# A change to a kernel

A Trainium2 kernel in raw Bass. Each change is traced through the code before it is run; then its result is given, and at the end why.

## The inputs

From the reference program:

~~~python
D_MODEL = 2048
BATCH = 1
SEQ = 512
DEPTH = 1
PLE_DIM = 256
D_FF = 4 * D_MODEL
MIX_WIDTH = D_MODEL
HG_WIDTH = MIX_WIDTH // 2
HG_HEAD_DIM = 128
HG_HEADS = HG_WIDTH // HG_HEAD_DIM
GLA_WIDTH = MIX_WIDTH - HG_WIDTH
GLA_HEADS = 4
GLA_DV = GLA_WIDTH // GLA_HEADS
GLA_DK = GLA_DV // 2
GLA_KEY_WIDTH = GLA_HEADS * GLA_DK
GLA_GATE_RANK = 16
GLA_GATE_NORM = 16.0
CONV_WIDTH = 4
CHUNK = 64
EPS = 1e-6
SPLIT_POINTS = (
    HG_WIDTH,
    2 * HG_WIDTH,
    3 * HG_WIDTH,
    4 * HG_WIDTH,
    4 * HG_WIDTH + GLA_KEY_WIDTH,
    4 * HG_WIDTH + 2 * GLA_KEY_WIDTH,
    4 * HG_WIDTH + 2 * GLA_KEY_WIDTH + GLA_WIDTH,
    4 * HG_WIDTH + 2 * GLA_KEY_WIDTH + 2 * GLA_WIDTH,
)
IN_WIDTH = 4 * HG_WIDTH + 2 * GLA_KEY_WIDTH + 2 * GLA_WIDTH + GLA_GATE_RANK
CONV_CH = 2 * GLA_KEY_WIDTH + GLA_WIDTH
kernel_name = "hgrn2_gla_parallel_hybrid"
_drawn_inputs = setup_inputs
def setup_inputs(seed: int = 0) -> dict:
    key = jax.random.key(seed)
    ks = jax.random.split(key, 24)
    f32 = jnp.float32
    def nrm(k, shape, scale):
        return jax.random.normal(k, shape, f32) * scale
    def gain(k, shape):
        return 1.0 + 0.02 * jax.random.normal(k, shape, f32)
    return {
        "x": nrm(ks[0], (BATCH, SEQ, D_MODEL), 1.0),
        "p": nrm(ks[1], (DEPTH, BATCH, SEQ, PLE_DIM), 1.0),
        "g_mix": gain(ks[2], (DEPTH, D_MODEL)),
        "w_in": nrm(ks[3], (DEPTH, D_MODEL, IN_WIDTH), D_MODEL ** -0.5),
        "lb_logits": nrm(ks[4], (DEPTH, HG_WIDTH), 1.0),
        "g_hg_norm": gain(ks[5], (DEPTH, HG_WIDTH)),
        "conv_w": nrm(ks[6], (DEPTH, CONV_WIDTH, CONV_CH), CONV_WIDTH ** -0.5),
        "w_gla_gate": nrm(ks[7], (DEPTH, GLA_GATE_RANK, GLA_KEY_WIDTH), GLA_GATE_RANK ** -0.5),
        "b_gla_gate": nrm(ks[8], (DEPTH, GLA_KEY_WIDTH), 0.1),
        "g_gla_norm": gain(ks[9], (DEPTH, GLA_WIDTH)),
        "w_out": nrm(ks[10], (DEPTH, MIX_WIDTH, D_MODEL), MIX_WIDTH ** -0.5),
        "g_mlp": gain(ks[11], (DEPTH, D_MODEL)),
        "w_up": nrm(ks[12], (DEPTH, D_MODEL, D_FF), D_MODEL ** -0.5),
        "w_down": nrm(ks[13], (DEPTH, D_FF, D_MODEL), D_FF ** -0.5),
        "g_ple": gain(ks[14], (DEPTH, D_MODEL)),
        "w_pg": nrm(ks[15], (DEPTH, D_MODEL, D_MODEL), D_MODEL ** -0.5),
        "w_pp": nrm(ks[16], (DEPTH, PLE_DIM, D_MODEL), PLE_DIM ** -0.5),
        "g_final": gain(ks[17], (D_MODEL,)),
    }
def setup_inputs(seed=0):
    import zlib
    import numpy as np
    out = dict(_drawn_inputs(seed))
    spreads = {}
    factors = {'g_mix': 2.698,
     'g_hg_norm': 88.39,
     'w_gla_gate': 4.88,
     'b_gla_gate': 41.476,
     'g_gla_norm': 93.001,
     'g_mlp': 11.916,
     'g_ple': 200.0,
     'g_final': 22.337,
     'p': 8.0,
     'w_pg': 8.0,
     'w_pp': 8.0}
    for name, (base, spread) in spreads.items():
        noise = np.random.default_rng([zlib.crc32(name.encode()), seed]).standard_normal(out[name].shape)
        drawn = base * np.exp(spread * noise) if base else spread * noise
        out[name] = __import__('jax').numpy.asarray(drawn.astype(out[name].dtype))
    for name, factor in factors.items():
        out[name] = (out[name] * factor).astype(out[name].dtype)
    return out
~~~

## The kernel

This version passes the check below. Parts that the changes do not touch are left out, as marked.

~~~python
import math
from contextlib import ExitStack
import concourse.bass as bass
from concourse import mybir
F32 = mybir.dt.float32
F32R = mybir.dt.float32r
BF16 = mybir.dt.bfloat16
U8 = mybir.dt.uint8
ALU = mybir.AluOpType
ACT = mybir.ActivationFunctionType
ds = bass.ds
P = 128
S = 512
NT = S // P
D = 2048
KT = D // P
# ... lines 17 to 23 left out
FF = 4 * D
PLE = 256
EPS = 1e-6
GATE_NORM = 16.0
CONV = 4
LEVELS = 7
EXP_MAX = 85.0
# ... lines 31 to 38 stand in the diff
COL_GV = COL_GK + GLA_KW
COL_GR = COL_GV + GLA_W
COL_CODE = IN_W - P
HG_UNITS, GLA_UNITS = 4, 6
U_HG = 0
U_CODE = U_HG + HG_UNITS * HG_HEADS
U_GLA = U_CODE + 1
U_OUT = U_GLA + GLA_UNITS * GLA_HEADS
# ... lines 47 to 53 left out
OUT_QUADS = KT // 4
# ... lines 55 to 66 left out
V_CONV, V_MIX, V_MLP, V_PLE, V_FINAL = 0, 64, 80, 96, 112
W_HG, W_GLA, W_LB, W_BG = 0, 8, 16, 24
N_VEC2 = 28
# ... lines 70 to 72 left out
LEVEL_AT = [(3, 0), (3, 256), (4, 0), (4, 256), (5, 0), (5, 256), (6, 0)]
class Head:
# ... lines 75 to 89 left out
    def unit(self, j):
        return Unit(U_GLA + j, GLA_UNITS, self.h) if self.gla else Unit(U_HG + j, HG_UNITS, self.h)
class Unit:
    def __init__(self, first, per=0, i=0):
        self.first, self.per, self.i = first, per, i
        self.u = first + per * i
        self.slot = first % 2
        self.turn = first // 2 + per // 2 * i
    def next(self):
        return Unit(self.first + 1, self.per, self.i)
def build(nc, x, p, g_mix, w_in, lb_logits, g_hg_norm, conv_w, w_gla_gate, b_gla_gate, g_gla_norm,
# ... lines 101 to 104 left out
    w_in_k = w_in[0].rearrange("(k q) n -> q k n", q=P)
# ... lines 106 to 112 left out
    with ctx:
        def sb(name, shape, dt=F32, stack=None):
            return (stack or ctx).enter_context(nc.sbuf_tensor(name, shape, dt))
        def sem(name):
            return ctx.enter_context(nc.semaphore(name))
# ... lines 118 to 122 left out
        w_raw = sb("w_raw", [P, 2, D])
        w_hi = sb("w_hi", [P, 2, D], F32R)
        w_lo = sb("w_lo", [P, 2, D], F32R)
        ident = sb("ident", [P, P])
        ones = sb("ones", [P, P])
        vec1 = sb("vec1", [P, P])
        vec2 = sb("vec2", [P, N_VEC2])
# ... lines 130 to 136 left out
        x_sum = sb("x_sum", [P, NT * NT])
        x_rs = sb("x_rs", [P, 3, NT])
        rs_u = sb("rs_u", [P, S])
# ... lines 140 to 145 left out
        x_in = y[:, :, :].rearrange("q (t c) s -> q t (c s)", t=NT)
# ... lines 147 to 150 left out
        zv = mx("zv", [P, 2, S])
# ... lines 152 to 163 left out
        A = mx("A", [P, NT * S])
# ... lines 165 to 167 left out
        x_square = zg[:, 0, :]
        x_rs_diag = norm[:, 2, :]
        rows1 = norm[:, 0, 0:P]
        rows2 = norm[:, 1, 0:P]
# ... lines 172 to 174 left out
        def at(name, offset, shape, dt=F32):
            return nc.alloc_sbuf_tensor_at(name, shape, dt, offset=offset)
        h = at("h", region1 + KT * D, [P, KT, S])
        region2 = region1 + 2 * KT * D
        araw = at("araw", region1, [P, 4, S])
        ring = at("ring", region1 + 4 * D, [P, 3, D])
        sums = at("sums", region2 + 2 * D, [P, 4, HALF])
        stage = at("stage", region2 + 4 * D, [P, PRODUCTS, 2, HALF], F32R)
        mix_squares = at("mix_squares", region2 + 12 * D, [P, S])
        tok = at("tok", region2 + 13 * D, [P, 3, NT])
        rs_neg = at("rs_neg", region2 + 13 * D + 64, [P, NT])
        rs_mlp = at("rs_mlp", region2 + 13 * D + 128, [P, 2, NT])
# ... lines 187 to 190 left out
        gate_e = at("gate_e", region0 + 16 * D, [P, NT, S])
        gate_inv = at("gate_inv", region0 + 20 * D, [P, 2, S])
        pp = at("pp", region0 + 22 * D, [P, NT, S])
        g_out = at("g_out", region0 + 26 * D, [P, D])
        squares = at("squares", region0 + 30 * D, [P, S])
        p_in = at("p_in", region0 + 32 * D, [P, NT, PLE])
        pp_raw = at("pp_raw", region0 + 34 * D, [P, 2, S])
        p_hi = at("p_hi", region0 + 36 * D, [P, 2, S], F32R)
        p_lo = at("p_lo", region0 + 38 * D, [P, 2, S], F32R)
        bank = [ctx.enter_context(nc.psum_tensor(f"bank{i}", [P, S], F32)) for i in range(8)]
        rows_landed, gate_landed, p_landed = sem("rows_landed"), sem("gate_landed"), sem("p_landed")
        w11_landed, w12_landed, w21_landed, w22_landed = (
            sem("w11_landed"), sem("w12_landed"), sem("w21_landed"), sem("w22_landed"))
        form_landed = [sem(f"form_landed{j}") for j in range(PRODUCTS)]
        pg_landed = [sem(f"pg_landed{i}") for i in range(3)]
        pp_landed, g_landed, form_stored = sem("pp_landed"), sem("g_landed"), sem("form_stored")
        x_landed = [sem(f"x_landed{c}") for c in range(NT)]
# ... lines 208 to 213 stand in the diff
        z_done, z_evac = sem("z_done"), sem("z_evac")
        u_hi_ready, u_lo_ready = sem("u_hi_ready"), sem("u_lo_ready")
        y_lo_ready = sem("y_lo_ready")
        u_read = sem("u_read")
        xT_ps = sem("xT_ps")
        x_squared, x_stat_step, x_stat_act = sem("x_squared"), sem("x_stat_step"), sem("x_stat_act")
# ... lines 220 to 256 left out
            return t.rearrange("q (n c) -> q n c", c=1 << lv)
        def diag_blocks(lv=None):
            v = A[:, :].rearrange("q (i c) -> q i c", c=512)[:, :, 0:P]
            if lv is None:
                return v
# ... lines 262 to 276 stand in the diff
            at = (s + 2) % 4
            return slice(at % 2 * 4 * HALF, (at % 2 + 1) * 4 * HALF), at // 2
        def hi_half(s):
            cols, at = w_half(s)
            return w_hi[:, at, cols]
        def lo_half(s):
            cols, at = w_half(s)
            return w_lo[:, at, cols]
# ... lines 285 to 288 left out
        def r21(G):
            return w_raw[:, 1, :]
        def r22(G):
            return w_raw[:, 0, :] if G % 2 else ring[:, 2, :]
        def r5(G):
            return ring[:, 2, :] if G % 2 else w_raw[:, 0, :]
# ... lines 295 to 326 left out
        def _(sp):
            def load_x(c):
                sp.dma_start(x_in[:, :, c * S:(c + 1) * S], x_tok[:, :, c * S:(c + 1) * S]).then_inc(x_landed[c], 16)
            def load(unit, src, k, at=0):
                if not isinstance(at, int):
                    sp.compute_val(at * 4)
                if not isinstance(unit.u, int) or unit.u >= 2:
                    sp.wait_ge(w_lo_ready, unit.u - 1)
                sp.dma_start(w_raw[:, unit.slot, :].rearrange("q (k m) -> q k m", k=k), src)\
                    .then_inc(raw_landed[unit.slot], 16)
            def load_hg(hd, j):
                col = (COL_F, COL_Q, COL_I, COL_G)[j] + hd.h * P
                load(hd.unit(j), w_in_k[:, :, ds(col, P)], KT, col)
            def load_out(n):
# ... lines 341 to 353 stand in the diff
            for rows in (P - RANK, P - 2 * RANK):
                sp.dma_start(w_gate[rows:rows + RANK, :], w_gla_gate[0]).then_inc(gate_landed, 16)
            with sp.Fori(1, HG_HEADS) as i:
                for j in range(HG_UNITS):
                    load_hg(Head("hg", i), j)
            load(Unit(U_CODE), w_in_k[:, :, COL_CODE:IN_W], KT)
            with sp.Fori(0, GLA_HEADS) as i:
                hd = Head("gla", i)
                for j, col in enumerate((COL_GK + i * P, COL_GQ + i * P, COL_GV + i * 2 * P, COL_GV + i * 2 * P + P,
                                         COL_GR + i * 2 * P, COL_GR + i * 2 * P + P)):
                    load(hd.unit(j), w_in_k[:, :, ds(col, P)], KT, col)
            for n in range(3):
                load_out(n)
            sp.wait_ge(vT_done, HEADS)
            for t in range(NT):
                sp.dma_start(h[:, :, t * P:(t + 1) * P], x_tok[:, t, :].rearrange("q (k c) -> q k c", c=P)).then_inc(h_landed, 16)
# ... lines 370 to 373 left out
            def store_forms(p):
                sp.wait_ge(form_lo, p + 1)
                sp.dma_start(forms_dram[p // PAIRS, :, :, p % PAIRS, :].rearrange("f q s -> q f s"),
                             stage[:, :, :, :].rearrange("q f l s -> q (f l) s").bitcast(F32)).then_inc(form_stored, 16)
            def load_form(c, j):
                f = FORM_AT[j]
                sp.wait_ge(form_stored, 16 * PAIRS * (c + 1))
                sp.dma_start(forms[:, f, :, :].rearrange("q l (k s) -> q l k s", k=PAIRS).bitcast(F32),
                             forms_dram[c, 2 * f:2 * f + 2].rearrange("l q k s -> q l k s")).then_inc(form_landed[j], 16)
            def load_down(dst, G, row, col, landed):
                c, g = group(G)
                k, m = c * CH + row * PAIRS, col * D // 2 + g * S
                sp.dma_start(dst.rearrange("q (k m) -> q k m", k=PAIRS),
                             w_down_k[:, k:k + PAIRS, m:m + S]).then_inc(landed, 16)
            for i in range(UPS):
                c, j = i // CH, UP_ORDER[i % CH]
                load(Unit(U_MLP + i), w_up_k[:, :, (c * CH + j) * P:(c * CH + j + 1) * P], KT)
# ... lines 391 to 396 left out
            sp.wait_ge(w_lo_ready, U_DOWN - 1)
            load_down(r21(0), 0, 1, 0, w21_landed)
            store_forms(UPS // 2 - 2)
            for j, rows in ((0, 4), (1, 8), (3, 4), (2, KT), (4, 8), (5, 12), (6, 12)):
                if rows == KT:
                    sp.wait_ge(z_done, U_DOWN)
                else:
                    sp.wait_ge(x_read, rows)
                load_form(0, j)
            def load_quad(r, i, after):
                n, q = NT * r + i, ROUNDS[r][0]
                sp.wait_ge(half_lo, after)
                sp.dma_start(ring[:, n % 3, :].rearrange("q (k m) -> q k m", k=4), quad(q, i)).then_inc(pg_landed[n % 3], 16)
            def load_pp(q):
                sp.dma_start(pp_raw[:, :, :], w_pp_k[:, :, q * S:(q + 1) * S]).then_inc(pp_landed, 16)
            for G in range(GROUPS):
# ... lines 413 to 415 left out
                def next_form(j):
                    if more:
                        sp.wait_ge(half_done, at + 2 * j + 2)
# ... lines 419 to 424 left out
                sp.wait_ge(half_lo, at + 6)
                load_down(r11(G + 1), G + 1, 0, 0, w11_landed)
                next_form(1)
                sp.wait_ge(half_lo, at + 8)
                load_down(r12(G + 1), G + 1, 0, 1, w12_landed)
                next_form(2)
                sp.wait_ge(half_lo, at + 10)
# ... lines 432 to 435 left out
                sp.wait_ge(half_lo, at + 12)
# ... lines 437 to 439 left out
            sp.wait_ge(half_lo, GATES)
            sp.dma_start(p_in[:, :, :], p_tok).then_inc(p_landed, 16)
            load_pp(0)
            sp.wait_ge(half_done, GATES)
            sp.dma_start(g_out[:, :], g_final.partition_broadcast(P)).then_inc(g_landed, 16)
            for n in range(3, 4 * (LAST + 1)):
# ... lines 446 to 448 left out
                if i == 0 and r < LAST:
                    sp.wait_ge(half_lo, gate_hu(r - 1, 4) + 1)
# ... lines 451 to 454 left out
            sp.wait_ge(tok_scaled, 1)
            store_out(0, 0, KT)
            sp.wait_ge(tok_scaled_act, 1)
            store_out(1, 0, KT)
            sp.wait_ge(tok_scaled_act, 2)
            store_out(3, 0, KT // 2)
            sp.wait_ge(tok_scaled, 2)
            store_out(2, 0, KT)
            sp.wait_ge(tok_scaled, 3)
            store_out(3, KT // 2, KT // 2)
            sp.wait_ge(out_stored, 16 * (NT + 1))
        @block.gpsimd
        def _(pool):
            def split_lo(unit):
                pool.wait_ge(w_hi_ready, unit.u + 1)
                pool.wait_ge(w_lo_ready, unit.u)
                pool.tensor_tensor(w_lo[:, unit.slot, :], w_raw[:, unit.slot, :],
                                   w_hi[:, unit.slot, :].bitcast(F32), ALU.subtract).then_inc(w_lo_ready, 1)
            pool.memset(ident[:], 0.0).then_inc(pool_step, 1)
# ... lines 474 to 485 left out
            for lv in range(LEVELS + 1):
                diagonal = lv == LEVELS
                half = P if diagonal else 1 << lv
# ... lines 489 to 515 left out
            pool.wait_ge(x_squared, NT * NT)
# ... lines 517 to 520 left out
            def differences(hd):
                for lv in range(LEVELS):
                    if hd.gla and lv == EARLY + 2:
                        split_lo(hd.unit(5))
# ... lines 525 to 534 left out
                    pool.tensor_tensor(tmp[:, lv % 2, :].rearrange("q (n c) -> q n c", c=2 << lv), bv, ref,
                                       ALU.subtract).then_inc(diff_ready, 1)
# ... lines 537 to 539 left out
            first = Head("hg", 0)
            differences(first)
# ... lines 542 to 550 left out
            for k in range(POOL_Y):
                pool.wait_ge(u_hi_ready, KT + k + 1)
                pool.tensor_tensor(u_lo[:, k, :], y[:, k, :], u_hi[:, k, :].bitcast(F32), ALU.subtract)\
                    .then_inc(u_lo_ready, 1)
            pool.wait_ge(g_landed, 16)
            for q in range(NT):
                for t in range(NT):
                    if q == NT - 1 and t >= 2:
                        continue
                    pool.wait_ge(out_squared, NT * q + t + 1)
                    pool.tensor_tensor(block_of_h(q, t), block_of_h(q, t), by_tile(g_out[:, q * S:(q + 1) * S]), ALU.mult)\
# ... lines 562 to 568 stand in the diff
                    act.wait_ge(z_done, done)
                act.wait_ge(raw_landed[unit.slot], 16 * unit.turn + 16)
                act.activation(w_hi[:, unit.slot, :], w_raw[:, unit.slot, :], ACT.Copy).then_inc(w_hi_ready, 1)
            def rms_ln_exp(buf, step, count, done, n):
                act.wait_ge(step, count)
                act.activation(buf[1], buf[0], ACT.Ln).then_inc(done, 1)
# ... lines 575 to 582 left out
            def inverse_1_plus_exp(n, scale, src=None):
                act.activation(ez[:], ez[:] if src is None else src, ACT.Exp, scale=scale).then_inc(sig_act, 1)
# ... lines 585 to 619 left out
            def place_cross(hd):
# ... lines 621 to 623 left out
                act.activation(A[:, P:2 * P], bank[6][:, 2 * P:3 * P], ACT.Copy)
                act.activation(A[:, 9 * P:10 * P], bank[6][:, 3 * P:4 * P], ACT.Copy)
                act.activation(A[:, 2 * P:4 * P], bank[7][:, 0:2 * P], ACT.Copy)
                act.activation(A[:, 5 * P:7 * P], bank[7][:, 2 * P:4 * P], ACT.Copy).then_inc(cross_placed, 1)
            def place_values(hd):
                act.wait_ge(vT_done, hd.H + 1)
                for v in range(hd.vt):
                    last = act.activation(V[:, :, v * P:(v + 1) * P],
                                          bank[2 + v][:, :].rearrange("q (t c) -> q t c", c=P), ACT.Copy)
# ... lines 633 to 636 left out
            def square_o(hd):
                act.wait_ge(o_done, hd.H + 1)
                act.wait_ge(y_ready, hd.H)
                for v in range(hd.vt):
                    act.activation(norm[:, v, :], bank[2 + 2 * v][:, :], ACT.Square)\
# ... lines 642 to 644 left out
            def iteration(hd, prev):
                def slot(j):
                    split_hi(hd.unit(j + 1), hd.unit(j).u)
                if prev:
                    slot(0)
                    place_cross(prev)
                    place_values(prev)
                    output_gates(prev)
                slot(1)
                if prev:
                    square_o(prev)
                else:
                    slot(2)
# ... lines 658 to 662 left out
                if prev:
                    slot(2)
                if prev:
                    head_norm(prev)
                if hd.gla:
                    silu(hd, "conv", 1)
                    slot(3)
# ... lines 670 to 672 left out
                slot(hd.late - 1)
                if hd.gla:
                    silu(hd, "conv", 3)
                level_exps(hd, range(EARLY + 1, LEVELS - 1))
                if hd.gla:
# ... lines 678 to 701 stand in the diff
            iteration(Head("hg", 0), None)
            with act.Fori(1, HG_HEADS) as i:
                iteration(Head("hg", i), Head("hg", i - 1))
            split_hi(Unit(U_CODE + 1), U_CODE)
            iteration(Head("gla", 0), Head("hg", HG_HEADS - 1))
# ... lines 707 to 709 left out
            def split_y(tiles):
                for k in tiles:
                    act.activation(u_hi[:, k, :], y[:, k, :], ACT.Copy).then_inc(u_hi_ready, 1)
# ... lines 713 to 717 left out
            def out_hi(n):
                split_hi(Unit(U_OUT + n), U_OUT + n - 1)
# ... lines 720 to 735 left out
            def turn_out_hi(k):
# ... lines 737 to 741 left out
                act.activation(u_hi[:, k, :], turn_bank(k)[:, :], ACT.Identity, scale=vec1[:, V_MLP + k:V_MLP + k + 1])\
                    .then_inc(u_hi_ready, 1)
            def square_mix(q, t):
# ... lines 745 to 748 left out
                act.activation(by_tile(mix_squares[:, :]), block_of_h(q, t), ACT.Square,
                               accum_out=x_sum[:, n:n + 1]).then_inc(mix_squared, 1)
# ... lines 751 to 758 left out
            def forms_hi(p, sums_too=True):
# ... lines 760 to 763 left out
                act.activation(stage[:, FORM_A11, 0, :], a[0][:, 0:HALF], ACT.Copy).then_inc(form_hi, 1)
# ... lines 765 to 767 left out
                act.activation(stage[:, FORM_SUMS:, 0, :], sums[:, :, :], ACT.Copy).then_inc(form_hi, 1)
            def square_up(i):
# ... lines 770 to 772 left out
                act.activation(araw[:, i % 4, :], bank[Unit(U_MLP + i).slot][:, :], ACT.Relu).then_inc(z_evac, 1)
                act.wait_ge(z_evac, U_OUT + i + 1)
                act.activation(araw[:, i % 4, :], araw[:, i % 4, :], ACT.Square).then_inc(a_ready, 1)
# ... lines 776 to 778 left out
            def down_hi(G, l):
# ... lines 780 to 798 left out
                act.activation(hi_half(s), part(half_of(G, l), i), ACT.Copy).then_inc(half_hi, 1)
# ... lines 800 to 829 left out
            def square_h(n):
# ... lines 831 to 834 left out
                act.activation(by_tile(squares[:, :]), block_of_h(b, t), ACT.Square,
                               accum_out=x_sum[:, NT * b + t:NT * b + t + 1]).then_inc(h_squared, 1)
# ... lines 837 to 847 left out
            def gate_hi(r, pos):
                s, q = gate_hu(r, pos), ROUNDS[r][0]
                act.wait_ge(half_done, s - 3)
                if pos == 4:
                    act.wait_ge(pp_landed, 16 * (q + 1))
                    src = pp_raw[:, :, :].rearrange("q k m -> q (k m)")
                else:
# ... lines 855 to 857 left out
                    src = part(ring[:, n % 3, :], z % 2)
                act.activation(hi_half(s), src, ACT.Copy).then_inc(half_hi, 1)
# ... lines 860 to 874 left out
            def square_out(q, t):
# ... lines 876 to 881 left out
                act.activation(by_tile(squares[:, :]), block_of_h(q, t), ACT.Square,
                               accum_out=x_sum[:, n:n + 1]).then_inc(out_squared, 1)
            def place_pp(q, t):
# ... lines 885 to 887 left out
                act.activation(pp[:, t, :], bank[4 * (q % 2) + t][:, :], ACT.Copy).then_inc(pp_placed, 1)
# ... lines 889 to 912 left out
            for r, (q, tiles) in enumerate(ROUNDS):
                for pos in range(GATE_HUS):
# ... lines 915 to 917 left out
                    if r == 0:
# ... lines 919 to 923 left out
                        if pos == 5:
                            for f in range(2):
                                act.wait_ge(xg_turned, KT + f + 1)
                                act.activation(p_hi[:, f, :], bank[2 + f][:, :], ACT.Copy).then_inc(xg_hi, 1)
# ... lines 928 to 935 left out
                    if r == LAST and pos == 6:
                        act.wait_ge(tok_step, 7)
                        act.wait_ge(gained, 14)
                        act.activation(h[:, :, P:2 * P], h[:, :, P:2 * P], ACT.Copy,
# ... lines 940 to 946 left out
            act.activation(h[:, 0:KT // 2, t * P:(t + 1) * P], h[:, 0:KT // 2, t * P:(t + 1) * P], ACT.Copy,
                           scale=tok[:, 1, t:t + 1]).then_inc(tok_scaled_act, 1)
        @block.vector
        def _(v):
            def split_lo(unit):
                v.wait_ge(w_hi_ready, unit.u + 1)
                if isinstance(unit.u, int) and unit.u == U_CODE:
                    hi = w_hi[:, unit.slot, :].rearrange("q (k c) -> q k c", c=P)
                    raw = w_raw[:, unit.slot, :].rearrange("q (k c) -> q k c", c=P)
                    v.tensor_tensor(hi[:, :, P - 2 * RANK:P - RANK], raw[:, :, P - RANK:P],
                                    hi[:, :, P - RANK:P].bitcast(F32), ALU.subtract).then_inc(w_lo_ready, 1)
# ... lines 958 to 966 stand in the diff
                v.wait_ge(done, count)
                v.tensor_tensor(buf[2], buf[1], buf[1], ALU.mult).then_inc(step, 1)
                v.wait_ge(step, n + 1)
                v.tensor_tensor(buf[2], buf[2], buf[0], ALU.mult).then_inc(step, 1)
                v.wait_ge(step, n + 2)
# ... lines 972 to 975 left out
            def refine_inverse(n):
# ... lines 977 to 980 left out
                v.scalar_tensor_tensor(out=inverse, in0=ez[:], scalar=2.0, in1=inverse, op0=ALU.subtract,
# ... lines 982 to 991 left out
            def forget_gate(hd, between=None):
                v.wait_ge(z_evac, hd.unit(0).u + 1)
# ... lines 994 to 1003 left out
                v.scalar_tensor_tensor(out=zf[:], in0=zf[:], scalar=0.0, in1=tmp[:, 1, :],
                                       op0=ALU.min, op1=ALU.subtract).then_inc(decay_step, 1)
# ... lines 1006 to 1009 left out
            def alpha_in(hd):
                v.wait_ge(alpha_ps, hd.h + 1)
                v.tensor_scalar(zf[:], bank[5][:, :], vec2[:, ds(hd.h + W_BG, 1)], None, ALU.add)\
                    .then_inc(decay_step, 1)
            def alpha_out(hd):
                v.wait_ge(decay_act, hd.before(5, 3) + 3)
                v.scalar_tensor_tensor(out=zf[:], in0=zf[:], scalar=0.0, in1=tmp[:, 1, :],
                                       op0=ALU.min, op1=ALU.subtract).then_inc(decay_step, 1)
# ... lines 1018 to 1021 left out
            def conv(hd, i, dst, ct):
                n = (4 * hd.h + i) * 4
                tap = lambda j: vec1[:, ds(ct + V_CONV + 16 * j, 1)]
                v.wait_ge(z_evac, hd.unit((0, 1, 2, 3)[i]).u + 1)
# ... lines 1026 to 1061 left out
            def place_levels(hd, levels):
                for lv in levels:
                    bk, at = LEVEL_AT[lv]
# ... lines 1065 to 1087 left out
            def output_gate(hd, between=()):
                for j in range(hd.vt):
                    v.wait_ge(z_evac, hd.unit((4 if hd.gla else 3) + j).u + 1)
# ... lines 1091 to 1112 left out
            def iteration(hd, prev):
                def slot(j):
                    if hd.gla and j == 4:
                        return
                    if hd.gla and j == 5:
                        v.wait_ge(w_lo_ready, hd.unit(5).u + 1)
                    split_lo(hd.unit(j + 1))
                if prev:
                    slot(0)
                    place_levels(prev, range(EARLY, LEVELS))
                    output_gate(prev)
                if prev is None:
                    slot(1)
                    v.wait_ge(stat_ps, 1)
                    v.tensor_copy(rs_u[:], bank[2][:, :]).then_inc(x_stat_step, 1)
                    v.wait_ge(x_stat_step, 8)
                evacuate(hd.unit(0), conv_in[:, CONV - 1:] if hd.gla else zf[:])
                if prev:
                    slot(1)
                if hd.gla:
# ... lines 1133 to 1136 left out
                    evacuate(hd.unit(1), conv_in[:, CONV - 1:])
                elif prev:
                    forget_gate(hd)
                    evacuate(hd.unit(1), zq[:])
                else:
                    def query():
                        evacuate(hd.unit(1), zq[:])
                        slot(2)
                    forget_gate(hd, query)
                if prev:
                    slot(2)
                    head_mean(prev)
                if hd.gla:
                    conv(hd, 1, zq[:], hd.h)
                if prev:
                    head_output(prev)
                if hd.gla:
                    apply_silu(hd, "conv", 1, zq[:], float(P) ** -0.5)
                    evacuate(hd.unit(2), conv_in[:, CONV - 1:])
                    slot(3)
                v.wait_ge(sig_step, SIG_V * (hd.operands() + 1))
                if not hd.gla:
                    v.wait_ge(z_evac, hd.unit(1).u + 1)
                if prev is None:
                    v.wait_ge(pool_step, POOL_STEPS)
                level_products(hd, range(EARLY + 1))
                if hd.gla:
                    conv(hd, 2, zv[:, 0, :], hd.h * 2 + 8)
# ... lines 1165 to 1171 stand in the diff
                place_early(hd)
                if hd.gla:
                    apply_silu(hd, "conv", 3, zv[:, 1, :])
                level_products(hd, range(EARLY + 1, LEVELS))
                cross_decay(hd)
                if hd.gla:
                    evacuate(hd.unit(4), zg[:, 0, :])
                    slot(5)
                cross_products(hd)
                if hd.gla:
# ... lines 1182 to 1205 stand in the diff
                    v.tensor_tensor(lb_e[:], lb_e[:], lb_r[:], ALU.mult).then_inc(lb_step, 1)
                    v.wait_ge(lb_step, 3)
                    v.tensor_tensor(lb[:], lb_e[:], lb_e[:], ALU.subtract).then_inc(lb_step, 1)
                    v.wait_ge(lb_step, 4)
                    v.tensor_scalar(minus_one_plus_lb[:], lb[:], -1.0, None, ALU.add).then_inc(lb_step, 1)
            v.wait_ge(x_squared, NT * NT)
            for n, width in enumerate((2 * NT, NT)):
                v.wait_ge(x_stat_step, n)
                v.tensor_tensor(x_sum[:, 0:width], x_sum[:, 0:width], x_sum[:, width:2 * width], ALU.add)\
# ... lines 1215 to 1217 left out
            mean_square(x_rs_bufs, x_sum[:, 0:NT], D, x_stat_step)
# ... lines 1219 to 1221 left out
            for t in range(NT):
                v.tensor_scalar(row(x_rs_diag, t), ident[:], x_rs[:, 1, t:t + 1], None, ALU.mult)\
# ... lines 1224 to 1228 left out
            split_lo(Unit(U_CODE + 1))
            evacuate(Unit(U_CODE), code)
# ... lines 1231 to 1235 left out
            def split_y(tiles):
                for k in tiles:
                    v.wait_ge(u_hi_ready, KT + k + 1)
                    v.tensor_tensor(u_lo[:, k, :], y[:, k, :], u_hi[:, k, :].bitcast(F32), ALU.subtract)\
                        .then_inc(y_lo_ready, 1)
            def out_lo(n):
                split_lo(Unit(U_OUT + n))
# ... lines 1243 to 1294 left out
            def forms_sum(p):
# ... lines 1296 to 1301 left out
                v.tensor_tensor(s1, a22, a21, ALU.subtract).then_inc(sum_step, 1)
# ... lines 1303 to 1309 left out
            def forms_lo(p):
# ... lines 1311 to 1317 left out
                v.tensor_tensor(stage[:, FORM_SUMS:, 1, :], sums[:, :, :], stage[:, FORM_SUMS:, 0, :].bitcast(F32),
                                ALU.subtract).then_inc(form_lo, 1)
# ... lines 1320 to 1326 left out
            def sum_t1(G, i):
                if G:
                    v.wait_ge(half_lo, HUS * G - 1 + i)
                else:
                    v.wait_ge(w_lo_ready, U_DOWN)
# ... lines 1332 to 1346 left out
            def add_products(u):
                j = u % PRODUCTS
                A = 2 if u // PRODUCTS % 2 == 0 else 0
                bk = (A, 4, A, 6, A, 6, A)[j]
                sign = (0, 0, 0, 1, 1, 0, 1)[j]
                rows, cols = ((0, 0), (0, 0), (1, 0), (1, 1), (1, 1), (1, 0), (0, 1))[j]
                b = 2 * cols + u // PRODUCTS % 2
                for t in range(2):
# ... lines 1355 to 1360 left out
                    dst = block_of_h(b, 2 * rows + t)
# ... lines 1362 to 1378 left out
            def turn_lo(n):
                v.wait_ge(xg_hi, n + 1)
                k = turn_tile(n)
                v.scalar_tensor_tensor(out=xg(n, 1), in0=bank[2 + n % 2][:, :], scalar=vec1[:, V_PLE + k:V_PLE + k + 1],
                                       in1=xg(n, 0).bitcast(F32), op0=ALU.mult, op1=ALU.subtract).then_inc(xg_lo, 1)
# ... lines 1384 to 1405 left out
            def gate_lo(r, pos):
                s = gate_hu(r, pos)
                v.wait_ge(half_hi, s + 1)
                if pos == 4:
                    src = pp_raw[:, :, :].rearrange("q k m -> q (k m)")
                else:
                    z = pos if pos < 4 else pos - 1
                    src = part(ring[:, (NT * r + z // 2) % 3, :], z % 2)
                v.tensor_tensor(lo_half(s), src, hi_half(s).bitcast(F32), ALU.subtract).then_inc(half_lo, 1)
# ... lines 1415 to 1462 left out
            for r, (q, tiles) in enumerate(ROUNDS):
                for pos in range(GATE_HUS):
# ... lines 1465 to 1493 left out
                    if r == LAST and pos == 6:
                        v.wait_ge(gained, 14)
                        rows = h[:, :, 0:P]
                        v.tensor_scalar(rows, rows, tok[:, 1, 0:1], None, ALU.mult).then_inc(tok_scaled, 1)
# ... lines 1498 to 1507 left out
            rows = h[:, :, 2 * P:3 * P]
            v.tensor_scalar(rows, rows, tok[:, 1, 2:3], None, ALU.mult).then_inc(tok_scaled, 1)
            rows = h[:, KT // 2:KT, 3 * P:S]
            v.tensor_scalar(rows, rows, tok[:, 1, 3:4], None, ALU.mult).then_inc(tok_scaled, 1)
        @block.tensor
        def _(pe):
# ... lines 1514 to 1520 left out
            def product(unit, r, bk, between=(), rows=range(KT), read=None):
                pe.wait_ge(w_lo_ready, unit.u + 1)
                if not isinstance(r, int) or r >= 2:
                    pe.wait_ge(z_evac, r - 1)
                for k in rows:
                    if k in between:
                        between[k]()
                    last = tri(bank[bk][:, :], *wtiles(unit, k), u_hi[:, k, :], u_lo[:, k, :], k == 0, k == KT - 1)
                    if read is not None and k < KT - 1:
                        last.then_inc(read, 1)
                if rows[-1] == KT - 1:
                    last.then_inc(z_done, 1)
            def early_scores(hd):
                pe.wait_ge(sig_step, SIG_V * (hd.operands() + 1))
                if not hd.gla:
                    pe.wait_ge(z_evac, hd.unit(1).u + 1)
# ... lines 1537 to 1542 left out
            def level_scores(hd, lv):
                pe.wait_ge(level_ready, LEVELS * hd.H + lv + 1)
                bk, at = LEVEL_AT[lv]
                for t in range(NT):
                    last = pe.matmul(bank[bk][:, at + t * 64:at + (t + 1) * 64], kl[:, lv % 4, t * P:(t + 1) * P],
# ... lines 1548 to 1564 left out
            def values(hd):
                if hd.gla:
                    pe.wait_ge(sig_step, SIG_V * (hd.sigmoid("conv", 3) + 1))
                else:
                    pe.wait_ge(z_evac, hd.unit(2).u + 1)
                for v in range(hd.vt):
                    for t in range(NT):
                        last = pe.transpose(bank[2 + v][:, t * P:(t + 1) * P], zv[:, v, t * P:(t + 1) * P], ident[:, :])
# ... lines 1573 to 1593 left out
            def alpha(hd):
                pe.wait_ge(alpha_w, hd.h + 1)
                pe.wait_ge(z_evac, U_CODE + 1)
                pe.wait_ge(level_placed, LEVELS * hd.H)
                pe.matmul(bank[5][:, :], w_gate_h[:, :], code, start=True, stop=True).then_inc(alpha_ps, 1)
            def first_iteration(hd):
                def step(j, k):
# ... lines 1601 to 1622 stand in the diff
                late_scores(hd)
            def iteration(hd, prev):
                between = {4: lambda: values(prev)}
                if prev.gla:
                    between[3] = lambda: cross_scores(prev)
                product(hd.unit(0), hd.unit(0).u, hd.unit(0).slot, between)
                outputs(prev)
                if hd.gla:
                    alpha(hd)
                product(hd.unit(1), hd.unit(1).u, hd.unit(1).slot)
                square_sums(prev)
                for j in range(2, hd.units):
                    product(hd.unit(j), hd.unit(j).u, hd.unit(j).slot, read=u_read if j == GLA_UNITS - 1 else None)
# ... lines 1636 to 1645 stand in the diff
                    pe.wait_ge(u_lo_ready, k - 5)
                for t in range(NT):
                    last = pe.transpose(bank[2 + k % 6][:, t * P:(t + 1) * P], x_in[:, t, k * P:(k + 1) * P],
                                        ident[:, :])
# ... lines 1650 to 1655 stand in the diff
                iteration(Head("hg", i), Head("hg", i - 1))
            pe.wait_ge(w_lo_ready, U_CODE + 1)
            pe.wait_ge(z_evac, U_CODE - 1)
            for k in range(KT):
                both = wtiles(Unit(U_CODE), k)[0]
# ... lines 1661 to 1672 left out
            def out_step(q, i, t, k):
                at = k * S
                slot = Unit(U_OUT + OUT_QUADS * q + i).slot
                rows, y_at = slice(t * P, (t + 1) * P), 4 * i + k
                return tri(bank[OUT_BANKS[q % 2][t]][:, :], u_hi[:, y_at, rows], u_lo[:, y_at, rows],
                           w_hi[:, slot, at:at + S], w_lo[:, slot, at:at + S], y_at == 0, y_at == KT - 1)
            def first_quad():
                pe.wait_ge(w_lo_ready, U_OUT + 1)
                pe.wait_ge(z_evac, U_OUT)
# ... lines 1682 to 1697 left out
            def out_quad(q, i, between=()):
                pe.wait_ge(w_lo_ready, U_OUT + OUT_QUADS * q + i + 1)
# ... lines 1700 to 1760 left out
            def down_half(G, l):
                s, j, i = HUS * G + l, l // 2, l % 2
                f = FORM_AT[j]
                A = 2 if G % 2 == 0 else 0
                bk = (A, 4, A, 6, A, 6, A)[j]
# ... lines 1766 to 1802 left out
            def gate_half(r, pos, between=()):
# ... lines 1804 to 1819 left out
                for t in tiles:
                    bk = bank[4 * (q % 2 if pos == 4 else (q + 1) % 2) + t][:, :]
                    for k in range(2):
                        rows = slice(t * P, (t + 1) * P)
# ... lines 1824 to 1865 left out
~~~

## The check

Each version is built for the chip and then run in the instruction-level simulator with its race detector on. The run must end, and the outputs must be finite and agree with the reference within bounds. A version can fail by a data race, a semaphore race, a deadlock, NaN or inf, wrong values, a read of memory that it has not written, or a refusal by the build. The simulator fills memory that was never written with NaN and refuses most reads of bytes that still belong to an earlier tile. The race detector takes semaphore waits and drains, with what follows from them, as order. Queue order serves between TensorE's matmuls and transposes, except in the row-tile case below; on another engine it does not order a compute instruction's write after an earlier compute instruction's read, whatever the distance. It also counts as data races, when nothing orders them, two engines on one PSUM bank and 32-partition quadrant, reads included; two matmuls from different row tiles of one tiling mode into one bank and quadrant; and two Pool instructions in which different Q7 cores both read or both write the same 16 partitions, the cores being counted from each operand's start partition. A wait on an engine's compute instruction covers its earlier compute instructions. Most reads of SBUF or PSUM bytes last written under another tensor's name are refused, padding included.

## Change 1, to the kernel above

~~~diff
--- before.py
+++ after.py
@@ -31,8 +31,12 @@
 LN_SHIFT = 62
 LN_MAX = 41.0
 EARLY = 3
-LAG = 6
+LAG = 8
 SPLIT = 6
+PARTS = 4
+PART_AT = {1: (0, 0), 3: (0, 1), 5: (0, 2), 7: (0, 3), 8: (1, 0), 10: (1, 1), 12: (1, 2), 14: (1, 3)}
+BEHIND = 5
+FIRST_BANK = 6
 COL_Q, COL_F, COL_I, COL_G = 0, HG_W, 2 * HG_W, 3 * HG_W
 COL_GQ = 4 * HG_W
 COL_GK = COL_GQ + GLA_KW
@@ -208,6 +212,9 @@
         h_landed = sem("h_landed")
         out_stored = sem("out_stored")
         raw_landed = [sem("raw_landed0"), sem("raw_landed1")]
+        mix_landed = sem("mix_landed")
+        first_landed = [sem(f"first_landed{j}") for j in range(PARTS - 1)]
+        first_hi, first_lo = sem("first_hi"), sem("first_lo")
         pool_step, vec_ps, vec_ready, lb_step, lb_exp = (
             sem("pool_step"), sem("vec_ps"), sem("vec_ready"), sem("lb_step"), sem("lb_exp"))
         w_hi_ready, w_lo_ready = sem("w_hi_ready"), sem("w_lo_ready")
@@ -262,15 +269,18 @@
             return v.rearrange("q i (n c) -> q i n c", c=2 << lv)[:, :, :, 1 << lv:2 << lv]
         def row(v, i):
             return v[:, i * P:(i + 1) * P]
-        def load_rows(engine, half):
-            groups = [(rows1, V_CONV, 64, conv_w[0].rearrange("j (c q) -> (j c) q", q=P))]
+        def load_rows(engine):
+            engine.dma_start(rows1[V_MIX:V_MIX + KT, :], g_mix[0].rearrange("(c q) -> c q", q=P)).then_inc(mix_landed, 16)
+            groups = [(rows2, at, n, g.rearrange("(c q) -> c q", q=P))
+                      for at, n, g in ((W_LB, 8, lb_logits[0]), (W_HG, 8, g_hg_norm[0]), (W_GLA, 8, g_gla_norm[0]),
+                                       (W_BG, 4, b_gla_gate[0]))]
+            groups += [(rows1, V_CONV, 64, conv_w[0].rearrange("j (c q) -> (j c) q", q=P))]
             groups += [(rows1, at, KT, g.rearrange("(c q) -> c q", q=P))
-                       for at, g in ((V_MIX, g_mix[0]), (V_MLP, g_mlp[0]), (V_PLE, g_ple[0]), (V_FINAL, g_final))]
-            groups += [(rows2, at, n, g.rearrange("(c q) -> c q", q=P))
-                       for at, n, g in ((W_HG, 8, g_hg_norm[0]), (W_GLA, 8, g_gla_norm[0]), (W_LB, 8, lb_logits[0]),
-                                        (W_BG, 4, b_gla_gate[0]))]
-            for rows, at, n, src in groups[half::2]:
+                       for at, g in ((V_MLP, g_mlp[0]), (V_PLE, g_ple[0]), (V_FINAL, g_final))]
+            for rows, at, n, src in groups:
                 engine.dma_start(rows[at:at + n, :], src).then_inc(rows_landed, 16)
+        def part_cols(j):
+            return slice(j * D // PARTS, (j + 1) * D // PARTS)
         def group(G):
             return G // 2, G % 2
         def w_half(s):
@@ -341,13 +351,19 @@
                 q, i = n // OUT_QUADS, n % OUT_QUADS
                 load(Unit(U_OUT + n), w_out_k[:, 4 * i:4 * i + 4, q * S:(q + 1) * S], 4)
             first = Head("hg", 0)
-            load_rows(sp, 0)
+            def load_part(j):
+                k, n = j * KT // PARTS, KT // PARTS
+                sp.dma_start(w_raw[:, 0, part_cols(j)].rearrange("q (k m) -> q k m", k=n),
+                             w_in_k[:, k:k + n, COL_F:COL_F + P])\
+                    .then_inc(first_landed[j] if j < PARTS - 1 else raw_landed[0], 16)
             load_x(0)
-            load_hg(first, 0)
+            load_part(0)
             load_x(1)
+            for j in range(1, PARTS):
+                load_part(j)
+            load_x(2)
             load_hg(first, 1)
-            for c in range(2, NT):
-                load_x(c)
+            load_x(3)
             load_hg(first, 2)
             load_hg(first, 3)
             sp.wait_ge(gate_zeroed, 1)
@@ -562,7 +578,7 @@
                         .then_inc(gained, 1)
         @block.scalar
         def _(act):
-            load_rows(act, 1)
+            load_rows(act)
             act.preload_act_table_set("natural_log_exp_and_others")
             def split_hi(unit, done):
                 if not isinstance(done, int) or done > 0:
@@ -678,24 +694,34 @@
                     slot(5)
                 level_exps(hd, range(LEVELS - 1, LEVELS))
                 cross_exps(hd)
+            def part_hi(u, j):
+                if u == 0 and j < PARTS - 1:
+                    act.wait_ge(first_landed[j], 16)
+                else:
+                    act.wait_ge(raw_landed[u], 16)
+                act.activation(w_hi[:, u, part_cols(j)], w_raw[:, u, part_cols(j)], ACT.Copy)\
+                    .then_inc(first_hi if j < PARTS - 1 else w_hi_ready, 1)
+            def square_x(n):
+                c, t = n // NT, n % NT
+                act.wait_ge(x_landed[c], 16)
+                if n:
+                    act.wait_ge(x_squared, n)
+                act.activation(x_square, x_in[:, t, c * S:(c + 1) * S], ACT.Square,
+                               accum_out=x_sum[:, n:n + 1]).then_inc(x_squared, 1)
             act.wait_ge(vec_ready, 1)
             for k in range(KT):
+                if k in PART_AT:
+                    part_hi(*PART_AT[k])
                 act.wait_ge(xT_ps, k + 1)
                 act.activation(u_hi[:, k, :], bank[2 + k % 6][:, :], ACT.Identity,
                                scale=vec1[:, V_MIX + k:V_MIX + k + 1]).then_inc(u_hi_ready, 1)
                 if k == 4:
-                    split_hi(Unit(1), 0)
-                if k == 2:
                     act.wait_ge(lb_step, 1)
                     act.activation(lb_e[:], lb_e[:], ACT.Exp).then_inc(lb_exp, 1)
-                c, t = k // NT, k % NT
-                act.wait_ge(x_landed[c], 16)
-                if k:
-                    act.wait_ge(x_squared, k)
-                act.activation(x_square, x_in[:, t, c * S:(c + 1) * S], ACT.Square,
-                               accum_out=x_sum[:, k:k + 1]).then_inc(x_squared, 1)
-                if k == 0:
-                    split_hi(Unit(0), 0)
+                if k >= BEHIND:
+                    square_x(k - BEHIND)
+            for n in range(KT - BEHIND, KT):
+                square_x(n)
             rms_ln_exp([x_rs[:, i, :] for i in range(3)], x_stat_step, 3, x_stat_act, 0)
             act.wait_ge(lb_step, 5)
             act.wait_ge(pool_step, 9)
@@ -958,9 +984,9 @@
                     return
                 v.tensor_tensor(w_lo[:, unit.slot, :], w_raw[:, unit.slot, :],
                                 w_hi[:, unit.slot, :].bitcast(F32), ALU.subtract).then_inc(w_lo_ready, 1)
-            def evacuate(unit, dst):
+            def evacuate(unit, dst, bk=None):
                 v.wait_ge(z_done, unit.u + 1)
-                v.tensor_tensor(dst, bank[unit.slot][:, :], rs_u[:], ALU.mult).then_inc(z_evac, 1)
+                v.tensor_tensor(dst, bank[unit.slot if bk is None else bk][:, :], rs_u[:], ALU.mult).then_inc(z_evac, 1)
             def mean_square(buf, ps, n, step):
                 v.tensor_scalar(buf[0], ps, 1.0 / n, EPS, ALU.mult, ALU.add).then_inc(step, 1)
             def refine(buf, out_, step, n, done, count):
@@ -1165,7 +1191,7 @@
                     apply_silu(hd, "conv", 2, zv[:, 0, :])
                     evacuate(hd.unit(3), conv_in[:, CONV - 1:])
                 else:
-                    evacuate(hd.unit(2), zv[:, 0, :])
+                    evacuate(hd.unit(2), zv[:, 0, :], None if prev else FIRST_BANK)
                 slot(hd.late - 1)
                 if hd.gla:
                     conv(hd, 3, zv[:, 1, :], hd.h * 2 + 9)
@@ -1182,24 +1208,34 @@
                     evacuate(hd.unit(5), zg[:, 1, :])
                 else:
                     evacuate(hd.unit(3), zg[:, 0, :])
+            def part_lo(u, j):
+                n = (PARTS - 1) * u + j + 1
+                if j < PARTS - 1:
+                    v.wait_ge(first_hi, n)
+                else:
+                    v.wait_ge(w_hi_ready, u + 1)
+                v.tensor_tensor(w_lo[:, u, part_cols(j)], w_raw[:, u, part_cols(j)],
+                                w_hi[:, u, part_cols(j)].bitcast(F32), ALU.subtract)\
+                    .then_inc(first_lo if j < PARTS - 1 else w_lo_ready, 1)
             v.wait_ge(vec_ps, 1)
-            v.tensor_copy(vec1[:], bank[1][:, 0:P])
-            v.tensor_copy(vec2[:], bank[1][:, P:P + N_VEC2]).then_inc(vec_ready, 1)
+            v.tensor_copy(vec1[:, V_MIX:V_MIX + KT], bank[1][:, S - KT:S]).then_inc(vec_ready, 1)
             logit = vec2[:, W_LB:W_LB + HG_HEADS]
             for k in range(KT):
+                if k in PART_AT:
+                    part_lo(*PART_AT[k])
                 v.wait_ge(u_hi_ready, k + 1)
                 v.scalar_tensor_tensor(out=u_lo[:, k, :], in0=bank[2 + k % 6][:, :],
                                        scalar=vec1[:, V_MIX + k:V_MIX + k + 1],
                                        in1=u_hi[:, k, :].bitcast(F32), op0=ALU.mult,
                                        op1=ALU.subtract).then_inc(u_lo_ready, 1)
-                if k == 0:
-                    v.wait_ge(vec_ready, 1)
+                if k == 2:
+                    v.wait_ge(vec_ps, 2)
+                    v.tensor_copy(vec1[:, V_CONV:V_MIX], bank[1][:, V_CONV:V_MIX])
+                    v.tensor_copy(vec1[:, V_MLP:P], bank[1][:, V_MLP:P])
+                    v.tensor_copy(vec2[:], bank[1][:, P:P + N_VEC2]).then_inc(vec_ready, 1)
+                    v.wait_ge(vec_ready, 2)
                     v.tensor_tensor(lb_e[:], logit, logit, ALU.subtract).then_inc(lb_step, 1)
-                if k == 0:
-                    split_lo(Unit(0))
-                if k == 5:
-                    split_lo(Unit(1))
-                if k == 4:
+                if k == 6:
                     v.wait_ge(lb_exp, 1)
                     v.reciprocal(lb_r[:], lb_e[:]).then_inc(lb_step, 1)
                     v.wait_ge(lb_step, 2)
@@ -1601,22 +1637,32 @@
                     last = tri(bank[j][:, :], *wtiles(hd.unit(j), k), u_hi[:, k, :], u_lo[:, k, :], k == 0, k == KT - 1)
                     if k == KT - 1:
                         last.then_inc(z_done, 1)
-                pe.wait_ge(w_lo_ready, 1)
+                def parts(u, k):
+                    if k % (KT // PARTS) == 0:
+                        j = k * PARTS // KT
+                        if j < PARTS - 1:
+                            pe.wait_ge(first_lo, (PARTS - 1) * u + j + 1)
+                        else:
+                            pe.wait_ge(w_lo_ready, u + 1)
                 for k in range(KT):
-                    if k + 4 < KT:
-                        x_tile(k + 4)
+                    parts(0, k)
                     pe.wait_ge(u_lo_ready, k + 1)
                     step(0, k)
+                    if k + 4 < KT and k:
+                        x_tile(k + 4)
+                        if k == 1:
+                            x_tile(4)
                     if k == LAG:
-                        pe.wait_ge(vec_ready, 1)
-                        pe.wait_ge(w_lo_ready, 2)
+                        pe.wait_ge(vec_ready, 2)
                     if k >= LAG:
+                        parts(1, k - LAG)
                         step(1, k - LAG)
                 for k in range(KT - LAG, KT):
+                    parts(1, k)
                     step(1, k)
                 pe.wait_ge(diag_ready, NT)
                 pe.matmul(bank[2][:, :], ones[:, :], x_rs_diag, start=True, stop=True).then_inc(stat_ps, 1)
-                product(hd.unit(2), hd.unit(2).u, hd.unit(2).slot)
+                product(hd.unit(2), 0, FIRST_BANK)
                 product(hd.unit(3), hd.unit(3).u, hd.unit(3).slot, rows=range(SPLIT))
                 early_scores(hd)
                 product(hd.unit(3), hd.unit(3).u, hd.unit(3).slot, rows=range(SPLIT, KT))
@@ -1636,10 +1682,10 @@
                     if j == hd.late - 2:
                         early_scores(hd)
                 late_scores(hd)
-            pe.wait_ge(rows_landed, 16 * 9)
+            mix = slice(V_MIX, V_MIX + KT)
+            pe.wait_ge(mix_landed, 16)
             pe.wait_ge(pool_step, 2)
-            pe.transpose(bank[1][:, 0:P], rows1, ident[:, :])
-            pe.transpose(bank[1][:, P:P + N_VEC2], rows2[0:N_VEC2, :], ident[0:N_VEC2, 0:N_VEC2]).then_inc(vec_ps, 1)
+            pe.transpose(bank[1][:, S - KT:S], rows1[mix, :], ident[mix, mix]).then_inc(vec_ps, 1)
             def x_tile(k):
                 pe.wait_ge(x_landed[k // 4], 16)
                 if k >= 6:
@@ -1650,6 +1696,10 @@
                 last.then_inc(xT_ps, 1)
             for k in range(4):
                 x_tile(k)
+            pe.wait_ge(rows_landed, 16 * 8)
+            pe.wait_ge(mix_landed, 16)
+            pe.transpose(bank[1][:, 0:P], rows1, ident[:, :])
+            pe.transpose(bank[1][:, P:P + N_VEC2], rows2[0:N_VEC2, :], ident[0:N_VEC2, 0:N_VEC2]).then_inc(vec_ps, 1)
             pe.wait_ge(pool_step, 3)
             first_iteration(Head("hg", 0))
             with pe.Fori(1, HG_HEADS) as i:
~~~

### Trace

**Step 1. Hunks in order.**
- Constants: `LAG` 6 to 8; new `PARTS`, `PART_AT`, `BEHIND`, `FIRST_BANK`.
- Semaphores: `mix_landed`, three `first_landed`, `first_hi`, `first_lo`.
- `load_rows(engine)`: g_mix rows are signalled on `mix_landed`, eight other groups on `rows_landed`; `part_cols` slices 512 columns.
- SP: unit 0 is loaded in four parts; the x chunks are reordered.
- ACT: all rows are loaded here; `part_hi` and `square_x` are new and the loop is rearranged.
- DVE: `evacuate` takes a bank; hg 0's unit 2 is read from bank 6; `part_lo`; vec1 is filled in two phases, `vec_ready` 1 and 2.
- PE: `parts`, x_tile order, unit 2 into bank 6, the g_mix transpose into bank 1 columns 496 to 511, later transposes into bank 1 columns 0 to 155.

**Step 2. Row loads.** The groups after g_mix are four for rows2 (8+8+8+4 = 28 = `N_VEC2`), conv_w, and three gains. That is eight, and PE waits `16 * 8`. The g_mix rows land at 64 to 79 under `mix_landed` 16. All 128 rows of rows1 are covered (64+16+16+16+16). The second wait on `mix_landed` is redundant. Counts agree.

**Step 3. Weight parts.** Part j carries KT rows 4j to 4j+3, 512 columns, into `w_raw[:, 0, part_cols(j)]`. Parts 0 to 2 signal their own `first_landed[j]`, and part 3 signals `raw_landed[0]` by 16. ACT's `part_hi(0, j)` waits accordingly. Does part 3 landing stand in for the others? It does not need to, since ACT waited for each. `first_hi` runs 1, 2, 3 for unit 0 and 4, 5, 6 for unit 1; DVE waits `(PARTS - 1) * u + j + 1`, giving the same numbers. `w_hi_ready` becomes 1 at k=7 and 2 at k=14. PE's `parts` uses the same arithmetic on `first_lo`. The arithmetic closes.

**Step 4. Possible deadlock.** PE trip k=4 needs part (0,1), which DVE makes before its k=3 tile. PE trip k=8 needs part (0,2), made before tile 5, and part (1,0), made before tile 8. DVE part (1,0) needs only ACT before tile 8, whose input `xT_ps` comes from trip 4 or earlier. Trip 12 needs (0,3), before tile 7, and (1,1), before tile 10. The tail trips need (1,2) and (1,3), before tiles 12 and 14, and every x_tile is issued by trip 11. DVE's k=2 wait on `vec_ps` 2 is met before `first_iteration`. ACT's `lb_step` 1 at k=4 comes from DVE's k=2, and DVE's `lb_exp` wait is at k=6. No cycle appears.

**Step 5. Bank 1, two phases.** PE runs:
`pe.transpose(bank[1][:, S - KT:S], rows1[mix, :], ident[mix, mix]).then_inc(vec_ps, 1)`,
then `x_tile(0..3)`, then the waits on `rows_landed` and `mix_landed`, then
`pe.transpose(bank[1][:, 0:P], rows1, ident[:, :])`.
DVE runs `v.wait_ge(vec_ps, 1)` and `v.tensor_copy(vec1[:, V_MIX:V_MIX + KT], bank[1][:, S - KT:S]).then_inc(vec_ready, 1)`.

Does anything make PE's second write wait for that DVE read? The candidates are the PE waits between them.
- `x_tile(k)` waits `x_landed[0]`, an SP DMA with no dependence on DVE. Its `u_lo_ready` wait exists only for `k >= 6`.
- `rows_landed` and `mix_landed` come from DMAs at the head of the ACT queue, issued before any ACT wait.
- `vec_ready` is first waited for by PE at `k == LAG`, far later, with value 2.

No edge exists. Columns 496 to 511 and 0 to 127 are disjoint, but they share one 2 KiB bank and all four quadrants. The Trainium skill's PSUM page says that a TensorE write and a VectorE read of one bank and quadrant collide whatever the columns, and asks for a guard by bank. The check counts this as a data race. The four x tiles in between offer time, not order.

**Step 6. The two narrow transposes.** The g_mix transpose has its operands at partitions 64 to 79 and the rows2 one at 0 to 27, both into bank 1. Could these be different row tiles with no order? Full 128-row transposes stand between them on the PE queue. Whether the detector takes order through those is not settled by the printed lines. It adds doubt only in the same class.

**Step 7. x_tile order.** In `first_iteration`, trip 0 issues no tile because of `and k`. Trip 1 runs `x_tile(k + 4)`, which is x_tile(5) into bank 7, and then `if k == 1: x_tile(4)` into bank 6. The first increment of those two raises `xT_ps` from 4 to 5. ACT at k=4 runs `act.wait_ge(xT_ps, k + 1)`, that is 5, and reads `bank[2 + k % 6]` = bank 6. The increment that meets it belongs to tile 5, so the writes of tile 4 are not ordered with the read. ACT could read bank 6 before or during its first write. That is a second unordered pair, and perhaps a read of unwritten PSUM. From trip 2 on (tile 6, bank 2, `u_lo_ready` 1) the order is natural again; the last is tile 15 at trip 11.

**Step 8. Bank 6 for unit 2.** `product(hd.unit(2), 0, FIRST_BANK)` skips the `z_evac` wait. The last x tile in bank 6 is k=10, and PE has waited `u_lo_ready` 16 by then, which covers DVE's read of it and, through `u_hi_ready`, ACT's. Level 6 also uses bank 6, but its scores wait for `level_ready`, which DVE's later `level_products` should supply after its `evacuate(hd.unit(2), ...)`; the incrementing line is left out. Unit 3 still waits `z_evac` 2 for bank 1. No clear fault here.

**Step 9. vec1 and squares.** `vec_ready` 2 follows the three copies on DVE, and ACT needs only the g_mix columns in its first loop, so value 1 serves. `square_x` has n = 0 to 10 in the loop and 11 to 15 after it, so `x_squared` reaches 16. x chunk 3 is needed first by x_tile(12) and is loaded before units 2 and 3.

**Step 10. Weighing.** Step 5's collision is certain on every schedule, because it is a missing happens-before edge. It is also met first, before `first_iteration` begins. Step 7 is also an unordered PSUM pair, with an unwritten read as its alternative face. The forecast is a data race on PSUM bank 1 between DVE's g_mix copy and PE's second set of row transposes.

Verdict before the run: it fails with a data race (chance of passing: 3 in 100).

### Result

The version failed with a data race.

~~~text
PsumBankConflict: PSUM bank conflict (core 0): PE WRITE(bank1) and the earlier DVE READ(bank1) both use PSUM bank 1, partitions 0-31, and nothing orders them: the earlier instruction is DVE instruction #1 and engine PE is only synchronized with DVE instructions through #0.
Prior Instruction I-3759 : DVE TensorCopy wait:S[vec_ps]>=1 out=[dt.float32@vec1_set+64:[[128, 128], [1, 16]]] in=[dt.float32@bank1_set+496:[[512, 128], [1, 16]]]  update:S[vec_ready]++1
Current Instruction I-7723 :  PE Matmult wait:S[mix_landed]>=16 out=[dt.float32@bank1_set:[[512, 128], [1, 128]]] in=[dt.float32@ident_set:[[128, 128], [1, 128]], dt.float32@norm_set:[[1536, 128], [1, 128]]] start_tensor_calc=True stop_tensor_calc=True is_transpose=True tile_size=(128, 128) tile_position=(0, 0) 
Prior Instruction Traceback:
  File
~~~

## Trying a fix

Step 5 names it: DVE instruction #1 is the TensorCopy at bank1+496, and the Matmult waiting `mix_landed` >= 16 is `pe.transpose(bank[1][:, 0:P], rows1, ident[:, :])`. PE knows DVE only through #0, so it needs `vec_ready` 1 first. Step 7's swapped tiles, 5 before 4, leave bank 6 unordered too.

~~~diff
--- before.py
+++ after.py
@@ -1650,7 +1650,7 @@
                     step(0, k)
                     if k + 4 < KT and k:
-                        x_tile(k + 4)
                         if k == 1:
                             x_tile(4)
+                        x_tile(k + 4)
                     if k == LAG:
                         pe.wait_ge(vec_ready, 2)
@@ -1698,4 +1698,5 @@
                 x_tile(k)
             pe.wait_ge(rows_landed, 16 * 8)
+            pe.wait_ge(vec_ready, 1)
             pe.wait_ge(mix_landed, 16)
             pe.transpose(bank[1][:, 0:P], rows1, ident[:, :])
~~~

PE's second group of transposes now follows the g_mix copy. That copy needs only `vec_ps` 1, so no cycle forms, and the wait also orders the two narrow transposes. With tile 4 first, `xT_ps` 5 again means bank 6 is filled. No count changes. The remaining risk is a fault in left-out lines around unit 2's use of bank 6 or the delayed squares; a pass is more likely than not. Chance of passing: 85 in 100.

The patched version passed the check.

The run confirms that the patched version clears the check; it was not run on a chip. It cures both faults: the new `pe.wait_ge(vec_ready, 1)` supplies the missing order, and `x_tile(4)` comes first. The wait rules out the overlap of the later row transposes with DVE's first copy, which is the fault itself. The two hunks ran together, so neither is proven alone, and no run reported the bank 6 fault.

## Why change 1 failed

The rule that decides is on the Trainium skill's PSUM page: two engines on one bank and 32-partition quadrant need an order, even at disjoint columns. In the kernel before change 1 both row transposes came before a single `vec_ps` increment, and PE waited `vec_ready` 1 before unit 1 reused bank 1. On a chip an actual overlap raises `PSUM_COLLISION` and can spoil the read; whether the transposes between always prevent one is not run.

The trace in hindsight. The forecast of the failure was right, and step 5 decided it. Step 10's "certain on every schedule" holds for the missing order that the detector reports, not for an actual overlap in time. Step 7's second fault follows from the printed code, but was not reported by a run, since the bank 1 conflict stopped the simulator first. The patched version does not have it: `x_tile(4)` now precedes `x_tile(k + 4)` at trip 1. The pass also settles, for the checker, step 4's deadlock question and step 8's bank 6 reuse. It does not settle step 6's doubt over the narrow transposes: the `vec_ready` wait, which follows `vec_ps` 1, orders the g_mix transpose before the later ones by semaphore, so their order through the queue alone is not run. Step 8 leaned on a left-out `level_ready` increment and said so.

To carry over. When one PSUM fill with one evacuation is split into two phases in the same bank and quadrant, check that the second TensorE write waits for the first read by VectorE or ScalarE, even at disjoint columns. When producers feeding one counting semaphore are reordered, check that the count each reader waits for can be reached only after the tile it takes is written.
